# A change to a kernel

A Trainium2 kernel in Tile. Each change is traced through the code before it is run; then its result is given, and at the end why.

## The inputs

From the reference program:

~~~python
D_MODEL = 1024
BATCH = 1
SEQ = 512
DEPTH = 2
N_MIXERS = 2
EPS = 1e-6
HYENA_ORDER = 2
HYENA_EMB_DIM = 33
HYENA_BANDS = (HYENA_EMB_DIM - 1) // 2
HYENA_FILTER_HIDDEN = 64
HYENA_SHORT_CONV = 3
HYENA_FAST_DECAY_PCT = 0.3
HYENA_SLOW_DECAY_PCT = 1.5
HYENA_DECAY_TARGET = 1e-2
HYENA_N_DIRS = 2
MLA_HEADS = 8
QK_NOPE = 128
QK_ROPE = 64
V_HEAD = 128
Q_LORA = 256
KV_LORA = 128
ROPE_THETA = 10000.0
Q_BLOCK = 128
SOFTMAX_SCALE = 1.0 / math.sqrt(QK_NOPE + QK_ROPE)
N_EXPERTS = 16
EXPERT_FF = 1024
EC_CAPACITY_FACTOR = 2
kernel_name = 'hybrid_hyena_mla_ecmoe_encoder'
~~~

The reference program's inputs, by name, type and shape:

~~~text
x: float32 [1, 512, 1024]
c: float32 [1, 1024]
positions: int32 [1, 512]
ada_w: float32 [2, 1024, 6144]
ada_b: float32 [2, 6144]
norm_mix_g: float32 [2, 1024]
norm_ffn_g: float32 [2, 1024]
hy_w_in: float32 [1, 1024, 3072]
hy_b_in: float32 [1, 3072]
hy_conv_w: float32 [1, 3, 3072]
hy_conv_b: float32 [1, 3072]
hy_f_w1: float32 [1, 33, 64]
hy_f_b1: float32 [1, 64]
hy_f_w2: float32 [1, 64, 64]
hy_f_b2: float32 [1, 64]
hy_f_w3: float32 [1, 64, 2048]
hy_f_freq: float32 [1, 64]
hy_f_bias: float32 [1, 1, 1024]
hy_w_out: float32 [1, 1024, 1024]
hy_b_out: float32 [1, 1024]
mla_w_in: float32 [1, 1024, 448]
mla_q_norm_g: float32 [1, 256]
mla_w_qb: float32 [1, 256, 1536]
mla_kv_norm_g: float32 [1, 128]
mla_w_kvb: float32 [1, 128, 2048]
mla_w_out: float32 [1, 1024, 1024]
moe_w_router: float32 [2, 1024, 16]
moe_w_gate: float32 [2, 16, 1024, 1024]
moe_w_up: float32 [2, 16, 1024, 1024]
moe_w_down: float32 [2, 16, 1024, 1024]
final_norm_g: float32 [1024]
~~~

## The kernel

This version passes the check below. Parts that the changes do not touch are left out, as marked.

~~~python
import math
from contextlib import ExitStack
import concourse.bass as bass
import concourse.tile as tile
# ... lines 5 to 10 stand in the diff
AF = mybir.ActivationFunctionType
OP = mybir.AluOpType
AX = mybir.AxisListType
P = 128
D = 1024
T = 512
NC = T // P
KD = D // P
HL = 512
EPS = 1e-6
NE = 16
CAP = 64
FF = 1024
HEADS = 8
SM_SCALE = 1.0 / math.sqrt(192.0)
TWO_PI = 2.0 * math.pi
MAGIC = 12582912.0
PI_A = 6.28125
PI_B = 0.0019340515136718750
PI_C = TWO_PI - PI_A - PI_B
def build(tc, ins, out, dbg=None):
    nc = tc.nc
    ctx = ExitStack()
    with ctx:
        _build(ctx, tc, nc, ins, out, dbg)
# ... lines 36 to 50 stand in the diff
        return psp.tile([P, HL], FT, name=name, tag="bk")
    def tap(name, ap):
        if dbg and name in dbg:
            nc.sync.dma_start(dbg[name], ap)
    def dram(name):
# ... lines 56 to 61 stand in the diff
    wf = sm.tile([P, 2, 64], FT, name="wf")
    V.memset(wf, 0.0)
    load(wf[0:33, 0, :], dram("hy_f_w1")[0])
    load(wf[0:64, 1, :], dram("hy_f_w2")[0])
    fb = sm.tile([64, 3], FT, name="fb")
    with nc.allow_non_contiguous_dma(reason="small columns"):
        for i, n in enumerate(("hy_f_b1", "hy_f_b2", "hy_f_freq")):
            load(fb[:, i:i + 1], dram(n)[0].rearrange("(p o) -> p o", o=1))
    v2 = t2("v2", [P, P])
    load(v2[0:8], dram("c")[0].rearrange("(a p) -> a p", p=P))
    load(v2[8:24], dram("norm_mix_g").rearrange("l (a p) -> (l a) p", p=P))
    load(v2[24:40], dram("norm_ffn_g").rearrange("l (a p) -> (l a) p", p=P))
    load(v2[40:42], dram("mla_q_norm_g")[0].rearrange("(a p) -> a p", p=P))
    load(v2[42:43], dram("mla_kv_norm_g")[0].rearrange("(a p) -> a p", p=P))
    v3 = t2("v3", [P, P])
    load(v3[4:100], dram("ada_b").rearrange("l (a p) -> (l a) p", p=P))
    pos_i = sm.tile([4, P], I32, name="pos_i")
    load(pos_i, dram("positions")[0].rearrange("(a p) -> a p", p=P))
    V.tensor_copy(v3[0:4], pos_i)
    v1 = t2("v1", [P, P])
    load(v1[0:24], dram("hy_b_in")[0].rearrange("(a p) -> a p", p=P))
    load(v1[24:96], dram("hy_conv_w")[0].rearrange("w (a p) -> (w a) p", p=P))
    load(v1[96:120], dram("hy_conv_b")[0].rearrange("(a p) -> a p", p=P))
    fbias = t4([P, D], "fbias")
    load(fbias[0:1], dram("hy_f_bias")[0])
    tq = sm.tile([P, 4], FT, name="tq")
    load(tq, dram("k_tq"))
    dl = t4([P, D], "dl")
    load(dl, dram("k_delta").rearrange("(o n) -> o n", o=1).to_broadcast([P, D]))
    w3s = slot([P, 2048], "w3s")
    V.memset(w3s, 0.0)
    load(w3s[0:64, :], dram("hy_f_w3")[0])
    dft = slot([P, 4, 4, P], "dft")
    load(dft, dram("k_dft").rearrange("s r q m -> q s r m"))
    Cm, Sm, IC, IS = (dft[:, i] for i in range(4))
    ada_q = []
    ada_acc = {}
    def ada_load(l, g, k):
        w_v = dram("ada_w")[l].rearrange("(k p) n -> p k n", p=P)
        w = slot([P, 2048], "ada_w")
        load(w, w_v[:, k, g * 2048:(g + 1) * 2048])
        ada_q.append((l, g, k, w))
    for k in range(4):
        ada_load(0, 0, k)
    x_sb = per.tile([P, NC, D], FT, name="x_sb")
# ... lines 107 to 116 left out
    ident = per.tile([P, P], FT, name="ident")
# ... lines 118 to 121 left out
    G.iota(iota1, pattern=[[1, CAP]], base=1, channel_multiplier=0, allow_small_or_imprecise_dtypes=True)
# ... lines 123 to 125 left out
    G.iota(tri, pattern=[[1, P]], base=0, channel_multiplier=-1, allow_small_or_imprecise_dtypes=True)
    V.tensor_scalar(tri, tri, 0.0, None, op0=OP.is_ge)
# ... lines 128 to 131 left out
    Sn = t2("Sn", [P, 4, P])
# ... lines 133 to 145 left out
    b_in = cols1[:, 0:24]
    cw = [cols1[:, 24 + 24 * i:48 + 24 * i] for i in range(3)]
    cb = cols1[:, 96:120]
    gmix = [cols2[:, 8 + 8 * l:16 + 8 * l] for l in range(2)]
    gffn = [cols2[:, 24 + 8 * l:32 + 8 * l] for l in range(2)]
# ... lines 151 to 153 left out
    mods = {}
    def ada_step():
# ... lines 156 to 159 left out
        for j in range(4):
            TE.matmul(acc[32 * j:32 * j + 32, :], csr[:, k, :], w[:, j * HL:(j + 1) * HL],
                      start=(k == 0), stop=(k == KD - 1))
        if k == KD - 1:
            row = t2("adarow")
            S.copy(row, acc)
            return lambda: ada_cols(l, g, row)
        return None
    def ada_cols(l, g, row):
        pt = bank("adat")
        for i in range(4):
            TE.transpose(pt[:, i * P:(i + 1) * P], row[:, i * P:(i + 1) * P], ident)
        col = per.tile([P, 4, 4], FT, name=f"mod{l}{g}")
        o = l * 48 + g * 16
        V.tensor_add(col, pt.rearrange("p (i j x) -> p j i x", i=4, x=32)[:, :, :, 0],
                     ab[:, o:o + 16].rearrange("p (j i) -> p j i", i=4))
        mods[l, g] = col.rearrange("p j i -> p (j i)")
    def bcast_cols(col8):
        dst = per.tile([P, D], FT, name="gbc", tag="gbc")
        for h in range(2):
            pb = bank("bc")
            for i in range(4):
                k = h * 4 + i
                dg = sm.tile([P, P], FT, name="dgp", tag="dgp", bufs=2)
                V.tensor_scalar(dg, ident, col8[:, k:k + 1], None, op0=OP.mult)
                TE.matmul(pb[:, i * P:(i + 1) * P], ones, dg, start=True, stop=True)
            S.copy(dst[:, h * HL:(h + 1) * HL], pb)
        return dst
    def scale_cols(col8, g, name):
        a = per.tile([P, KD], FT, name=name)
        V.scalar_tensor_tensor(a, col8, 1.0, g, op0=OP.add, op1=OP.mult)
        return a
    def rstd_of(src, n, width, name):
        ss = sm.tile([P, n], FT, name=name + "_ss")
        for c in range(n):
            scr = t2("scr").bitcast(BF16)
            S.activation(scr[:, 0:width], src(c), AF.Square, accum_out=ss[:, c:c + 1])
        r = sm.tile([P, n], FT, name=name + "_r")
        V.tensor_scalar(r, ss, 1.0 / width, EPS, op0=OP.mult, op1=OP.add)
        G.tensor_tensor(r, r, half[:, 0:n], op=OP.pow)
        return r
    def diags(r, n):
        dg = t2("dg", [P, 4, P])
        for c in range(n):
# ... lines 204 to 223 stand in the diff
        V.tensor_scalar(kf, kf, MAGIC, None, op0=OP.add)
        V.tensor_scalar(kf, kf, -MAGIC, None, op0=OP.add)
        V.scalar_tensor_tensor(dst, kf, -PI_A, a, op0=OP.mult, op1=OP.add)
        V.scalar_tensor_tensor(dst, kf, -PI_B, dst, op0=OP.mult, op1=OP.add)
        if shift:
            V.tensor_scalar(dst, dst, shift, None, op0=OP.add)
        V.scalar_tensor_tensor(dst, kf, -PI_C, dst, op0=OP.mult, op1=OP.add)
        V.tensor_scalar(dst, dst, math.pi, -math.pi, op0=OP.min, op1=OP.max)
    cur = zf
    for i in range(2):
        pb = bank("f")
        TE.matmul(pb[0:64, :], wf[:, i, :], cur, start=True, stop=True)
        ang = t2("fang")
        V.tensor_scalar(ang[0:64], pb[0:64, :], fb[:, i:i + 1], fb[:, 2:3], op0=OP.add, op1=OP.mult)
        red = t2("fred")
        reduce_angle(red[0:64], ang[0:64], 0.0, [64, HL])
        cur = t2("fh")
        V.memset(cur, 0.0)
        S.activation(cur[0:64], red[0:64], AF.Sin)
    S.activation(csr, cols2[:, 0:8, None].to_broadcast([P, KD, 32]), AF.Silu)
    hfb = [[slot([P, 4, HL], f"hfb{d}{h}") for h in range(2)] for d in range(2)]
    for r in range(4):
        dec = t4([P, D], "dec")
        S.activation(dec, dl, AF.Exp, scale=tq[:, r:r + 1])
        for h in range(2):
            sl = slice(h * HL, (h + 1) * HL)
            pair = []
            for d in range(2):
                pb = bank("f3")
                TE.matmul(pb, cur[:, r * P:(r + 1) * P], w3s[:, d * D + h * HL:d * D + (h + 1) * HL], start=True, stop=True)
                dst = t2("fd") if r % 2 == 0 else hfb[d][h][:, r, :]
                V.tensor_mul(dst, pb, dec[:, sl])
                pair.append(dst)
            if r == 0:
                V.tensor_add(pair[0][0:1], pair[0][0:1], fbias[0:1, sl])
                V.memset(pair[1][0:1], 0.0)
            if r % 2 == 0:
                G.tensor_tensor(hfb[0][h][:, r, :], pair[0], pair[1], op=OP.add)
                V.tensor_tensor(hfb[1][h][:, r, :], pair[0], pair[1], op=OP.subtract)
        ada_step()
        if r % 2:
# ... lines 265 to 325 stand in the diff
            if fins:
                fins.pop(0)()
            if ada_q:
                f = ada_step()
# ... lines 330 to 421 stand in the diff
        V.tensor_mul(tm, pb, g1bc[:, sl])
        V.tensor_add(x_sb[:, c, sl], x_sb[:, c, sl], tm)
    def load_wo(w_dram):
        w_v = w_dram.rearrange("(k p) n -> p k n", p=P)
        ws = []
        for a in range(4):
            w = slot([P, 2, D], "wo")
# ... lines 429 to 443 stand in the diff
        def __init__(self, l):
            self.items = [(l, n, e, a) for e in range(NE) for n in ("moe_w_gate", "moe_w_up", "moe_w_down") for a in range(4)]
            self.tiles = []
        def fetch(self, n):
            while len(self.tiles) < min(n, len(self.items)):
                l, name, e, a = self.items[len(self.tiles)]
                w = slot([P, 2, FF], "w")
                load(w, dram(name)[l, e].rearrange("(k p) n -> p k n", p=P)[:, 2 * a:2 * a + 2, :])
                self.tiles.append(w)
        def get(self, e, m):
            self.fetch((e * 3 + m + 1) * 4)
            ts = self.tiles[(e * 3 + m) * 4:(e * 3 + m) * 4 + 4]
            return lambda k: ts[k // 2][:, k % 2, :]
    def moe_prep(l, A2, B2):
        wra = t2("wra", [P, KD, 32])
        V.memset(wra, 0.0)
        TT(wra[:, :, 0:NE], wrs[:, l], A2[:, :, None].to_broadcast([P, KD, NE]), op=OP.mult)
        B2r = t4([P, KD, P], "B2r")
        V.tensor_copy(B2r, B2[:, :, None].to_broadcast([P, KD, P]))
        pbz = bank("rb")
        for k in range(KD):
            TE.matmul(pbz[:, 0:NE], B2r[:, k, :], wrs[:, l, k, :], start=(k == 0), stop=(k == KD - 1))
        rb = sm.tile([P, NE], FT, name="rbias")
        V.tensor_copy(rb, pbz[:, 0:NE])
        return wra, rb
    def x1T_chunk(xT, ss, c):
        for kh in range(2):
            pt = bank("x1t")
            for i in range(4):
                k = kh * 4 + i
                TE.transpose(pt[:, i * P:(i + 1) * P], x_sb[:, c, k * P:(k + 1) * P], ident)
            (V.tensor_copy if kh else S.copy)(xT[kh][:, :, c * P:(c + 1) * P], pt.rearrange("p (i q) -> p i q", i=4))
        scr = t2("scr").bitcast(BF16)
        S.activation(scr[:, 0:D], x_sb[:, c, :], AF.Square, accum_out=ss[:, c:c + 1])
    def rstd_fin(ss):
        r = sm.tile([P, NC], FT, name="xn_r")
# ... lines 480 to 486 stand in the diff
        for rr in range(2):
            for j in range(4):
                k = rr * 4 + j
                TE.matmul(pl[32 * j:32 * j + 32, :], wra[:, k, :], xT[k // 4][:, k % 4, :], start=(rr == 0), stop=(rr == 1))
        part = t2("lpart")
        V.tensor_copy(part, pl)
        pl2 = bank("lg2")
        for c in range(NC):
            TE.matmul(pl2[:, c * NE:(c + 1) * NE], part[:, c * P:(c + 1) * P], sel16, start=True, stop=True)
        lg = sm.tile([P, NC, NE], FT, name="lgt")
        for c in range(NC):
            V.scalar_tensor_tensor(lg[:, c, :], pl2[:, c * NE:(c + 1) * NE], r[:, c:c + 1], rb, op0=OP.mult, op1=OP.add)
        mx = sm.tile([P, NC], FT, name="lmx")
        V.tensor_reduce(out=mx, in_=lg, op=OP.max, axis=AX.X)
        TT(lg, lg, mx[:, :, None].to_broadcast([P, NC, NE]), op=OP.subtract)
        S.activation(lg, lg, AF.Exp)
        V.tensor_reduce(out=mx, in_=lg, op=OP.add, axis=AX.X)
        V.reciprocal(mx, mx)
        TT(lg, lg, mx[:, :, None].to_broadcast([P, NC, NE]), op=OP.mult)
        pa = bank("aff")
        for c in range(NC):
            TE.transpose(pa[0:NE, c * P:(c + 1) * P], lg[:, c, :], ident)
# ... lines 509 to 514 stand in the diff
            V.match_replace(out=aff[0:NE], in_to_replace=v8, in_values=aff[0:NE], imm_value=-1.0)
        V.tensor_scalar(aff[0:NE], aff[0:NE], 0.0, None, op0=OP.is_lt)
        pm = bank("pm")
        for c in range(NC):
            TE.transpose(pm[:, c * NE:(c + 1) * NE], aff[0:NE, c * P:(c + 1) * P], ident[0:NE, 0:NE])
        mT = sm.tile([P, NC, NE], FT, name="mT")
        mTf = mT.rearrange("p c e -> p (c e)")
        V.tensor_copy(mTf, pm[:, 0:NC * NE])
        pf = bank("pf")
        TE.matmul(pf[:, 0:NC * NE], tri, mTf, start=True, stop=False)
        for c in range(1, NC):
            TE.matmul(pf[:, c * NE:NC * NE], ones, mTf[:, 0:(NC - c) * NE], start=False, stop=(c == NC - 1))
        sv = sm.tile([P, NC, NE], FT, name="sv")
        V.tensor_mul(sv.rearrange("p c e -> p (c e)"), pf[:, 0:NC * NE], mTf)
        xn = [slot([P, 2, D], "xn2") for _ in range(2)]
        for c in range(NC):
            S.activation(xn[c // 2][:, c % 2, :], x_sb[:, c, :], AF.Copy, scale=r[:, c:c + 1])
        gb = []
        def gather(pr):
            ohT = t2("ohT", [P, NC, 2, CAP])
            TT(ohT, iota1[:, None, None, :].to_broadcast([P, NC, 2, CAP]),
               sv[:, :, 2 * pr:2 * pr + 2, None].to_broadcast([P, NC, 2, CAP]), op=OP.is_equal)
            xs = t4([P, KD, P], "xs")
            for kh in range(2):
                pg = bank("pg")
                for i in range(4):
                    k = kh * 4 + i
# ... lines 542 to 544 left out
                for i in range(4):
                    k = kh * 4 + i
                    if i % 2:
                        V.tensor_scalar(xs[:, k, :], pg[:, i * P:(i + 1) * P], A2[:, k:k + 1], B2[:, k:k + 1], op0=OP.mult, op1=OP.add)
                    else:
                        S.activation(xs[:, k, :], pg[:, i * P:(i + 1) * P], AF.Identity, bias=B2[:, k:k + 1], scale=A2[:, k:k + 1])
            return ohT, xs
        def scatter_hots(pr, ohT):
            og = t4([P, NC, 3, CAP], "og")
            TT(og[:, :, 0:2], ohT, lg[:, :, 2 * pr:2 * pr + 2, None].to_broadcast([P, NC, 2, CAP]), op=OP.mult)
            V.tensor_copy(og[:, :, 2], og[:, :, 0])
            oh = []
            for sw in range(2):
                po = bank("oh")
# ... lines 559 to 578 left out
        def hid_T(sg):
# ... lines 580 to 582 left out
            hT = t2("hT", [P, 4, 2, CAP])
            S.copy(hT.rearrange("p i f c -> p (i f c)"), ph)
            return hT
        def down(e, q, hT, pye):
            wd = ws.get(e, 2)
            for k in range(KD):
                f, i = divmod(k, 4)
                for dh in range(2):
                    po = 64 * (q ^ dh)
                    TE.matmul(pye[dh][po:po + 64, :], hT[:, i, f, :], wd(k)[:, dh * HL:(dh + 1) * HL],
                              start=(k == 0), stop=(k == KD - 1))
        def scatter(pye, oh, last):
            yes = []
            for dh in range(2):
                ye = t2("ye")
                V.tensor_mul(ye, pye[dh], gb[0][:, dh * HL:(dh + 1) * HL])
                yes.append(ye)
            for c in range(NC):
                for dh in range(2):
                    pb = bank("sc")
                    TE.matmul(pb, oh[dh][:, c * P:(c + 1) * P], yes[dh], start=True, stop=True)
                    sl = slice(dh * HL, (dh + 1) * HL)
                    V.tensor_add(x_sb[:, c, sl], x_sb[:, c, sl], pb)
# ... lines 606 to 608 left out
        gb.append(bcast_cols(g2))
        for pr in range(NE // 2):
            ohT, xs = cur_g
            pye = [bank("pye") for _ in range(2)]
# ... lines 613 to 616 left out
            hT = hid_T(sg)
            down(2 * pr, 0, hT, pye)
            sg = gate_up(2 * pr + 1, xs, 1)
            hT = hid_T(sg)
            down(2 * pr + 1, 1, hT, pye)
            lastc = None
            if pr + 1 == NE // 2:
                ss = sm.tile([P, NC], FT, name="xss", tag="xss", bufs=2)
                def lastc(c):
                    scr = t2("scr").bitcast(BF16)
                    S.activation(scr[:, 0:D], x_sb[:, c, :], AF.Square, accum_out=ss[:, c:c + 1])
# ... lines 628 to 638 stand in the diff
    G.tensor_mul(bo, bo, g1bc)
    for c in range(NC):
        G.tensor_add(x_sb[:, c, :], x_sb[:, c, :], bo)
# ... lines 642 to 676 stand in the diff
    angf = ang.rearrange("p c f -> p (c f)")
    rot = t2("rot", [P, 2, NC, 32])
    sn, co = rot[:, 0], rot[:, 1]
    for dst, sh in ((sn, 0.0), (co, math.pi / 2)):
# ... lines 681 to 694 stand in the diff
    dq = diags(rq, NC)
    lat = slot([P, 3, T], "lat")
    for i in (2, 0, 1):
        pt = bank("lat")
        for c in range(NC):
            TE.matmul(pt[:, c * P:(c + 1) * P], a_sb[:, c, i * P:(i + 1) * P], (dq, dq, dk)[i][:, c, :], start=True, stop=True)
        V.tensor_scalar(lat[:, i, :], pt, (gq[:, 0:1], gq[:, 1:2], gkv)[i], None, op0=OP.mult)
    def rope(dst, src, n, c):
        cb_ = co[:, c, None, None, :].to_broadcast([P, n, 2, 32])
        sb_ = sn[:, c, None, None, :].to_broadcast([P, n, 2, 32])
        tc_, ts_ = t2("rc", [P, HL // 64, 2, 32]), t2("rs", [P, HL // 64, 2, 32])
        TT(tc_[:, 0:n], src, cb_, op=OP.mult)
# ... lines 707 to 712 stand in the diff
        for h in range(2):
# ... lines 714 to 726 stand in the diff
        for k in range(2):
            pe_v = wqs[k].rearrange("p (h x) -> p h x", x=192)[:, :, 128:192]
# ... lines 729 to 758 stand in the diff
    LOOK = 2
# ... lines 760 to 769 stand in the diff
        pe = t2("pe")
        S.activation(pe, pb, AF.Exp, scale=SM_SCALE, bias=st[:, 0:1], accum_out=st[:, 1:2])
        V.reciprocal(st[:, 2:3], st[:, 1:2])
        V.tensor_scalar(pe, pe, st[:, 2:3], None, op0=OP.mult)
        return pe
    def probs_T(i, pe):
        hd, qc = divmod(i, NC)
        if qc == 0:
            pTs[hd] = slot([P, NC, T], "pT")
        pt = bank("pt")
        for kc in range(NC):
            TE.transpose(pt[:, kc * P:(kc + 1) * P], pe[:, kc * P:(kc + 1) * P], ident)
        V.tensor_copy(pTs[hd][:, :, qc * P:(qc + 1) * P], pt.rearrange("p (i q) -> p i q", i=4))
    def values(hd):
# ... lines 784 to 796 stand in the diff
            probs_T(j, pes.pop(j))
# ... lines 798 to 808 stand in the diff
    load(fg, dram("final_norm_g").rearrange("(o n) -> o n", o=1).to_broadcast([P, D]))
    rf = rstd_fin(ss)
    o_v = out[0].rearrange("(c p) d -> p c d", p=P)
    for c in range(NC):
        V.scalar_tensor_tensor(x_sb[:, c, :], x_sb[:, c, :], rf[:, c:c + 1], fg, op0=OP.mult, op1=OP.mult)
        load(o_v[:, c], x_sb[:, c])
def shape_constants():
    import numpy as np
    f32 = np.float32
    L = T
    th = math.pi * (2 * np.arange(P) + 1) / 1024.0
# ... lines 820 to 830 left out
    order = n.reshape(-1)
    k_zf = np.ascontiguousarray(z[order].T)
    lo = math.log(1e-2) / 0.3
    hi = math.log(1e-2) / 1.5
    k_delta = np.abs(np.linspace(lo, hi, D, dtype=f32))
    k_tq = np.ascontiguousarray(-t[n].T)
    k_invf = (f32(10000.0) ** (-np.arange(0, 64, 2, dtype=f32) / f32(64))).astype(f32)
    return {"k_dft": k_dft, "k_zf": k_zf, "k_delta": k_delta, "k_tq": k_tq, "k_invf": k_invf}
_INS = ['x', 'c', 'positions', 'ada_w', 'ada_b', 'norm_mix_g', 'norm_ffn_g', 'hy_w_in', 'hy_b_in', 'hy_conv_w',
        'hy_conv_b', 'hy_f_w1', 'hy_f_b1', 'hy_f_w2', 'hy_f_b2', 'hy_f_w3', 'hy_f_freq', 'hy_f_bias', 'hy_w_out',
        'hy_b_out', 'mla_w_in', 'mla_q_norm_g', 'mla_w_qb', 'mla_kv_norm_g', 'mla_w_kvb', 'mla_w_out',
# ... lines 842 to 858 left out
~~~

## The check

Each version is built for the chip and then run in the instruction-level simulator with its race detector on. The run must end, and the outputs must be finite and agree with the reference within bounds. A version can fail by a data race, a semaphore race, a deadlock, NaN or inf, wrong values, a read of memory that it has not written, or a refusal by the build. The simulator fills memory that was never written with NaN and refuses most reads of bytes that still belong to an earlier tile. Tile gives a tile its slot at its first write; tiles of one tag take their slots in the order in which the code first writes them, while other ready work may be reordered; a deadlock over slots is found when the kernel is built.

## Change 1, to the kernel above

~~~diff
--- before.py
+++ after.py
@@ -5,6 +5,7 @@
 from concourse import mybir
 from concourse.masks import make_identity
 FT = mybir.dt.float32
+FR = mybir.dt.float32r
 BF16 = mybir.dt.bfloat16
 I32 = mybir.dt.int32
 U32 = mybir.dt.uint32
@@ -36,15 +37,15 @@
 def _build(ctx, tc, nc, I, out, dbg):
     V, S, G, TE = nc.vector, nc.scalar, nc.gpsimd, nc.tensor
     per = ctx.enter_context(tc.tile_pool(name="per", bufs=1))
-    big = ctx.enter_context(tc.tile_pool(name="big", bufs=18))
-    med = ctx.enter_context(tc.tile_pool(name="med", bufs=3))
-    t2p = ctx.enter_context(tc.tile_pool(name="t2p", bufs=11))
+    big = ctx.enter_context(tc.tile_pool(name="big", bufs=17))
+    med = ctx.enter_context(tc.tile_pool(name="med", bufs=4))
+    t2p = ctx.enter_context(tc.tile_pool(name="t2p", bufs=12))
     sm = ctx.enter_context(tc.tile_pool(name="sm", bufs=1))
     psp = ctx.enter_context(tc.tile_pool(name="psp", bufs=8, space=bass.MemoryType.PSUM))
-    def slot(shape, name):
-        return big.tile(shape, FT, name=name, tag="S")
-    def t2(name, shape=None):
-        return t2p.tile(shape or [P, HL], FT, name=name, tag="t2")
+    def slot(shape, name, dt=FT):
+        return big.tile(shape, dt, name=name, tag="S")
+    def t2(name, shape=None, dt=FT):
+        return t2p.tile(shape or [P, HL], dt, name=name, tag="t2")
     def t4(shape, name):
         return med.tile(shape, FT, name=name, tag="t4")
     def bank(name="bk"):
@@ -56,6 +57,15 @@
         return I[name]
     TT = V.tensor_tensor
     load = nc.sync.dma_start
+    def split(hi, lo, src):
+        S.copy(hi, src)
+        TT(lo, src, hi.bitcast(FT), op=OP.subtract)
+    def mm3(ps, terms):
+        n = len(terms)
+        for i, (ah, al, bh, bl) in enumerate(terms):
+            TE.matmul(ps, ah, bh, start=(i == 0), stop=False)
+            TE.matmul(ps, ah, bl, start=False, stop=False)
+            TE.matmul(ps, al, bh, start=False, stop=(i == n - 1))
     zf = t2("zf")
     V.memset(zf, 0.0)
     load(zf[0:33, :], dram("k_zf"))
@@ -204,20 +214,16 @@
             V.tensor_scalar(dg[:, c, :], ident, r[:, c:c + 1], None, op0=OP.mult)
         return dg
     def normed_T(A, B, dg):
-        hs = []
-        for kh in range(2):
-            hT = slot([P, 4, T], "hmT")
-            hs.append(hT)
-            for i in range(4):
-                k = kh * 4 + i
-                pt = bank("hmt")
-                for c in range(NC):
-                    TE.matmul(pt[:, c * P:(c + 1) * P], x_sb[:, c, k * P:(k + 1) * P], dg[:, c, :], start=True, stop=True)
-                if k % 2:
-                    V.tensor_scalar(hT[:, i, :], pt, A[:, k:k + 1], B[:, k:k + 1], op0=OP.mult, op1=OP.add)
-                else:
-                    S.activation(hT[:, i, :], pt, AF.Identity, bias=B[:, k:k + 1], scale=A[:, k:k + 1])
-        return lambda k: hs[k // 4][:, k % 4, :]
+        hi = [slot([P, 4, T], "hmh", FR) for _ in range(2)]
+        lo = [slot([P, 4, T], "hml", FR) for _ in range(2)]
+        for k in range(KD):
+            pt = bank("hmt")
+            for c in range(NC):
+                TE.matmul(pt[:, c * P:(c + 1) * P], x_sb[:, c, k * P:(k + 1) * P], dg[:, c, :], start=True, stop=True)
+            full = t2("hmf")
+            V.tensor_scalar(full, pt, A[:, k:k + 1], B[:, k:k + 1], op0=OP.mult, op1=OP.add)
+            split(hi[k // 4][:, k % 4, :], lo[k // 4][:, k % 4, :], full)
+        return lambda k: (hi[k // 4][:, k % 4, :], lo[k // 4][:, k % 4, :])
     def reduce_angle(dst, a, shift, shape):
         kf = t2("kf")[0:shape[0], 0:shape[1]]
         V.tensor_scalar(kf, a, 1.0 / TWO_PI, shift / TWO_PI, op0=OP.mult, op1=OP.add)
@@ -265,61 +271,60 @@
             ada_step()
     NQ = 4
     QW = D // NQ
-    def butterflies(E, dst):
-        e = [E(r) for r in range(4)]
-        ab_, cd = [], []
-        for i, o in ((0, ab_), (1, cd)):
-            cp = t2("ecp")
-            S.copy(cp, e[i + 2])
-            for op in (OP.add, OP.subtract):
-                t = t2("bf", [P, 2, QW])
-                TT(t.rearrange("p s n -> p (s n)"), e[i], cp, op=op)
-                o.append(t)
-        (a, bb), (c, d) = ab_, cd
-        TT(dst[:, 0], a, c, op=OP.add)
-        TT(dst[:, 1], a, c, op=OP.subtract)
+    def butterflies(b01, b23, dst):
+        cp = t2("ecp")
+        S.copy(cp, b23)
+        sm_, df = t2("bsum", [P, 2, 2, P]), t2("bdif", [P, 2, 2, P])
+        TT(sm_.rearrange("p a s n -> p (a s n)"), b01, cp, op=OP.add)
+        TT(df.rearrange("p a s n -> p (a s n)"), b01, cp, op=OP.subtract)
+        TT(dst[:, 0], sm_[:, 0], sm_[:, 1], op=OP.add)
+        TT(dst[:, 1], sm_[:, 0], sm_[:, 1], op=OP.subtract)
+        bb, d = df[:, 0], df[:, 1]
         TT(dst[:, 2, 0], bb[:, 0], d[:, 1], op=OP.subtract)
         TT(dst[:, 2, 1], bb[:, 1], d[:, 0], op=OP.add)
         TT(dst[:, 3, 0], bb[:, 0], d[:, 1], op=OP.add)
         TT(dst[:, 3, 1], bb[:, 1], d[:, 0], op=OP.subtract)
     Ks = []
-    def filter_quarter(q):
-        h, o = divmod(q * QW, HL)
-        sl = slice(o, o + QW)
-        def EK(r):
+    def filter_chunk(ch):
+        h, o = divmod(ch * P, HL)
+        sl = slice(o, o + P)
+        if ch % 2 == 0:
+            Ks.append(slot([P, 2, 4, 2, P], "K"))
+        pbs = [bank("ek") for _ in range(2)]
+        for r in range(4):
             rb = (4 - r) % 4
-            pb = bank("ek")
+            pc_, ps_ = (pbs[r // 2][:, (r % 2) * 256 + j * P:(r % 2) * 256 + (j + 1) * P] for j in range(2))
             if r % 2 == 0:
-                TE.matmul(pb[:, 0:QW], Cm[:, r, :], hfb[0][h][:, r, sl], start=True, stop=True)
-                TE.matmul(pb[:, QW:], Sm[:, r, :], hfb[1][h][:, r, sl], start=True, stop=True)
+                TE.matmul(pc_, Cm[:, r, :], hfb[0][h][:, r, sl], start=True, stop=True)
+                TE.matmul(ps_, Sm[:, r, :], hfb[1][h][:, r, sl], start=True, stop=True)
             else:
-                TE.matmul(pb[:, 0:QW], Cm[:, r, :], hfb[0][h][:, r, sl], start=True, stop=False)
-                TE.matmul(pb[:, 0:QW], Cm[:, rb, :], hfb[1][h][:, rb, sl], start=False, stop=True)
-                TE.matmul(pb[:, QW:], Sm[:, r, :], hfb[0][h][:, r, sl], start=True, stop=False)
-                TE.matmul(pb[:, QW:], Sn[:, rb, :], hfb[1][h][:, rb, sl], start=False, stop=True)
-            return pb
-        kt = slot([P, 4, 2, QW], f"K{q}")
-        butterflies(EK, kt)
-        Ks.append(kt)
-    filter_quarter(0)
+                TE.matmul(pc_, Cm[:, r, :], hfb[0][h][:, r, sl], start=True, stop=False)
+                TE.matmul(pc_, Cm[:, rb, :], hfb[1][h][:, rb, sl], start=False, stop=True)
+                TE.matmul(ps_, Sm[:, r, :], hfb[0][h][:, r, sl], start=True, stop=False)
+                TE.matmul(ps_, Sn[:, rb, :], hfb[1][h][:, rb, sl], start=False, stop=True)
+        butterflies(pbs[0], pbs[1], Ks[-1][:, ch % 2])
+    filter_chunk(0)
+    filter_chunk(1)
     ada_step()
-    filter_quarter(1)
+    filter_chunk(2)
     fin = ada_step()
     r0 = rstd_of(lambda c: x_sb[:, c, :], NC, D, "xn")
     dg0 = diags(r0, NC)
-    filter_quarter(2)
+    filter_chunk(3)
     fin()
     sh1, sc1 = mods[0, 0][:, 0:8], mods[0, 0][:, 8:16]
     A1 = scale_cols(sc1, gmix[0], "A1")
-    filter_quarter(3)
+    for ch in range(4, KD):
+        filter_chunk(ch)
+    w1b = per.tile([P, 24], FT, name="w1b")
+    V.tensor_mul(w1b, cw[1], b_in)
+    V.tensor_add(w1b, w1b, cb)
     win_v = dram("hy_w_in")[0].rearrange("(k p) n -> p k n", p=P)
     def load_win(col):
         w = slot([P, KD, QW], "win")
         load(w, win_v[:, :, col:col + QW])
         return w
-    def load_quarter(q):
-        return [load_win(o + q * QW) for o in (2 * D, D, 0)]
-    todo = [(0, 1, k) for k in range(KD)] + [(0, 2, k) for k in range(KD)] + [(1, g, k) for g in range(3) for k in range(KD)]
+    todo = [(0, g, k) for g in (1, 2) for k in range(KD)]
     fins = []
     def fill(n):
         for _ in range(n):
@@ -330,92 +335,104 @@
                 if f:
                     fins.append(f)
     def conv_chunk(w, wi, cc, dst):
+        ws = slot([P, 2, KD, P], "wsp", FR)
+        split(ws[:, 0], ws[:, 1], w[:, :, wi * P:(wi + 1) * P])
         pb = bank("u")
-        for k in range(KD):
-            TE.matmul(pb, w[:, k, wi * P:(wi + 1) * P], hm(k), start=(k == 0), stop=(k == KD - 1))
+        mm3(pb, [(ws[:, 0, k], ws[:, 1, k], *hm(k)) for k in range(KD)])
         pd = t2("pad", [P, T + 2])
         G.memset(pd[:, 0:T + 2:T + 1], 0.0)
         S.activation(pd[:, 1:T + 1], pb, AF.Identity, bias=b_in[:, cc:cc + 1])
-        V.tensor_scalar(dst, pd[:, 1:T + 1], cw[1][:, cc:cc + 1], cb[:, cc:cc + 1], op0=OP.mult, op1=OP.add)
+        S.activation(dst, pb, AF.Identity, bias=w1b[:, cc:cc + 1], scale=cw[1][:, cc:cc + 1])
         V.scalar_tensor_tensor(dst, pd[:, 0:T], cw[0][:, cc:cc + 1], dst, op0=OP.mult, op1=OP.add)
         V.scalar_tensor_tensor(dst, pd[:, 2:T + 2], cw[2][:, cc:cc + 1], dst, op0=OP.mult, op1=OP.add)
-    def z_T(zt, z, i):
+    def z_T(z):
         pz = bank("pz")
         zv = z.rearrange("p (q r) -> p r q", r=4)
         for r in range(4):
             TE.transpose(pz[:, r * P:(r + 1) * P], zv[:, r, :], ident)
-        S.copy(zt[:, :, i * P:(i + 1) * P], pz.rearrange("p (r q) -> p r q", r=4))
-    def z_dft(q, zt):
-        def EZ(r):
-            pb = bank("ez")
-            TE.matmul(pb[:, 0:QW], Cm[:, r, :], zt[:, r, :], start=True, stop=True)
-            TE.matmul(pb[:, QW:], Sm[:, r, :], zt[:, r, :], start=True, stop=True)
-            return pb
-        Pz = slot([P, 4, 2, QW], "Pz")
-        butterflies(EZ, Pz)
-        K = Ks[q]
-        M = slot([P, 4, 2, QW], "Mz")
-        Y = slot([P, 4, 2, QW], "Yz")
+        zt = t2("zt", [P, 4, P])
+        S.copy(zt.rearrange("p r n -> p (r n)"), pz)
+        return zt
+    def z_dft(ch, zt):
+        pbs = [bank("ez") for _ in range(2)]
+        for r in range(4):
+            for j, M in ((0, Cm), (1, Sm)):
+                o = (r % 2) * 256 + j * P
+                TE.matmul(pbs[r // 2][:, o:o + P], M[:, r, :], zt[:, r, :], start=True, stop=True)
+        Pz = t4([P, 4, 2, P], "Pz")
+        butterflies(pbs[0], pbs[1], Pz)
+        K = Ks[ch // 2][:, ch % 2]
+        M = t4([P, 4, 2, P], "Mz")
+        Y = t4([P, 4, 2, P], "Yz")
         TT(M, Pz, K, op=OP.mult)
         TT(Y[:, :, 0], M[:, :, 0], M[:, :, 1], op=OP.subtract)
         TT(M[:, :, 0], Pz[:, :, 0], K[:, :, 1], op=OP.mult)
         TT(M[:, :, 1], Pz[:, :, 1], K[:, :, 0], op=OP.mult)
         TT(Y[:, :, 1], M[:, :, 0], M[:, :, 1], op=OP.add)
-        Sg = M
+        Sg, Gz = M, Pz
         TT(Sg[:, 0::2], Y[:, 0::2], Y[:, 1::2], op=OP.add)
         TT(Sg[:, 1::2], Y[:, 0::2], Y[:, 1::2], op=OP.subtract)
-        TT(Y[:, 0], Sg[:, 0], Sg[:, 2], op=OP.add)
-        TT(Y[:, 2], Sg[:, 0], Sg[:, 2], op=OP.subtract)
-        TT(Y[:, 1, 0], Sg[:, 1, 0], Sg[:, 3, 1], op=OP.add)
-        TT(Y[:, 1, 1], Sg[:, 1, 1], Sg[:, 3, 0], op=OP.subtract)
-        TT(Y[:, 3, 0], Sg[:, 1, 0], Sg[:, 3, 1], op=OP.subtract)
-        TT(Y[:, 3, 1], Sg[:, 1, 1], Sg[:, 3, 0], op=OP.add)
-        return Y
-    def inverse(Gq, ch):
-        i = ch % 2
+        gt = TT if ch >= 6 else G.tensor_tensor
+        gt(Gz[:, 0], Sg[:, 0], Sg[:, 2], op=OP.add)
+        gt(Gz[:, 2], Sg[:, 0], Sg[:, 2], op=OP.subtract)
+        gt(Gz[:, 1, 0], Sg[:, 1, 0], Sg[:, 3, 1], op=OP.add)
+        gt(Gz[:, 1, 1], Sg[:, 1, 1], Sg[:, 3, 0], op=OP.subtract)
+        gt(Gz[:, 3, 0], Sg[:, 1, 0], Sg[:, 3, 1], op=OP.subtract)
+        gt(Gz[:, 3, 1], Sg[:, 1, 1], Sg[:, 3, 0], op=OP.add)
+        return Gz
+    yTs = []
+    def inverse(ch, Gz, x0):
         py = bank("py")
         for r in range(4):
             for g, M in ((0, IC), (1, IS)):
-                TE.matmul(py[:, r * P:(r + 1) * P], Gq[:, r, g, i * P:(i + 1) * P], M[:, r, :],
-                          start=(g == 0), stop=(g == 1))
-        yv = yT[ch // 4][:, ch % 4, :].rearrange("p (q r) -> p r q", r=4)
-        V.tensor_mul(yv, py.rearrange("p (r q) -> p r q", r=4), yv)
-    wq_next = load_quarter(0)
+                TE.matmul(py[:, r * P:(r + 1) * P], Gz[:, r, g], M[:, r, :], start=(g == 0), stop=(g == 1))
+        xv = x0.rearrange("p (q r) -> p r q", r=4)
+        TT(xv, py.rearrange("p (r q) -> p r q", r=4), xv, op=OP.mult)
+        split(yTs[ch // 2][:, ch % 2, 0], yTs[ch // 2][:, ch % 2, 1], x0)
+    raws = {}
+    order = [(o, q) for q in range(NQ) for o in (2, 1, 0)]
+    def fetch_raw(n):
+        while len(raws) < min(n, len(order)):
+            o, q = order[len(raws)]
+            raws[o, q] = load_win(o * D + q * QW)
+            for _ in range(1 + len(raws) % 2):
+                if todo and len(raws) > 2:
+                    ada_load(*todo.pop(0))
+    fetch_raw(2)
     hm = normed_T(A1, sh1, dg0)
-    yT = [slot([P, 4, T], f"yT{i}") for i in range(2)]
     pend = []
     for q in range(NQ):
-        wv, wx, w0 = wq_next
-        for a in todo[10 * q:10 * q + 5]:
-            ada_load(*a)
-        if q + 1 < NQ:
-            wq_next = load_quarter(q + 1)
-        for a in todo[10 * q + 5:10 * q + 10]:
-            ada_load(*a)
-        zt = t4([P, 4, QW], "zt")
-        zq = []
+        zs, x0s = [], []
+        for i in range(2):
+            fetch_raw(3 * q + 2 + i)
+            ch = 2 * q + i
+            cv = t2("cv")
+            conv_chunk(raws[2, q], i, 16 + ch, cv)
+            if pend and q + 1 == NQ:
+                inverse(*pend.pop(0))
+            fill(1)
+            cx = t2("cx")
+            fetch_raw(3 * q + 3 + i)
+            conv_chunk(raws[1, q], i, 8 + ch, cx)
+            V.tensor_mul(cv, cv, cx)
+            zs.append(cv)
+            if pend:
+                inverse(*pend.pop(0))
+            if i:
+                zt = z_T(zs[0])
+            fill(1)
         for i in range(2):
             ch = 2 * q + i
-            cv = t2("cv")
-            conv_chunk(wv, i, 16 + ch, cv)
-            if zq:
-                z_T(*zq.pop())
+            fetch_raw(3 * q + 4 + i)
+            x0 = t2("x0")
+            conv_chunk(raws[0, q], i, ch, x0)
+            Gz = z_dft(ch, zt)
+            if i == 0:
+                zt = z_T(zs[1])
+            if i:
+                yTs.append(slot([P, 2, 2, T], "yT", FR))
+            pend.append((ch, Gz, x0))
             fill(1)
-            cx = t2("cx")
-            conv_chunk(wx, i, 8 + ch, cx)
-            z = t2("z")
-            V.tensor_mul(z, cv, cx)
-            zq.append((zt, z, i))
-            if pend:
-                inverse(pend[0], ch - 2)
-            fill(1)
-        conv_chunk(w0, 0, 2 * q, yT[q // 2][:, (2 * q) % 4, :])
-        z_T(*zq.pop())
-        fill(2)
-        Gq = z_dft(q, zt)
-        conv_chunk(w0, 1, 2 * q + 1, yT[q // 2][:, (2 * q + 1) % 4, :])
-        fill(2)
-        pend = [Gq]
     def add_gated(c, h, pb, g1bc):
         sl = slice(h * HL, (h + 1) * HL)
         tm = t2("tm")
@@ -429,15 +446,41 @@
             load(w, w_v[:, 2 * a:2 * a + 2, :])
             ws.append(w)
         return ws
-    def out_proj(lhs, ws, g1bc, after):
-        for c in range(NC):
-            for h in range(2):
+    def split_wo(ws):
+        wh, wl = [], []
+        for w in ws:
+            h, lo = slot([P, 2, D], "woh", FR), slot([P, 2, D], "wol", FR)
+            split(h, lo, w)
+            wh.append(h)
+            wl.append(lo)
+        return wh, wl
+    def out_proj(lhs, ws, g1bc, mid, after):
+        wh, wl = ws
+        def term(k, c, h):
+            ah, al = lhs(k)
+            cs_, hs_ = slice(c * P, (c + 1) * P), slice(h * HL, (h + 1) * HL)
+            return ah[:, cs_], al[:, cs_], wh[k // 2][:, k % 2, hs_], wl[k // 2][:, k % 2, hs_]
+        def part(pb, c, h, ks):
+            for k in ks:
+                ah, al, bh, bl = term(k, c, h)
+                TE.matmul(pb, ah, bh, start=(k == 0), stop=False)
+                TE.matmul(pb, ah, bl, start=False, stop=False)
+                TE.matmul(pb, al, bh, start=False, stop=(k == KD - 1))
+        ch = [(c, h) for c in range(NC) for h in range(2)]
+        first = {}
+        for c, h in ch[:4]:
+            first[c, h] = bank("po")
+            part(first[c, h], c, h, range(KD - 2))
+        mid()
+        for c, h in ch:
+            if (c, h) in first:
+                pb = first[c, h]
+                part(pb, c, h, range(KD - 2, KD))
+            else:
                 pb = bank("po")
-                for k in range(KD):
-                    TE.matmul(pb, lhs(k)[:, c * P:(c + 1) * P], ws[k // 2][:, k % 2, h * HL:(h + 1) * HL],
-                              start=(k == 0), stop=(k == KD - 1))
-                add_gated(c, h, pb, g1bc)
-            if c:
+                part(pb, c, h, range(KD))
+            add_gated(c, h, pb, g1bc)
+            if c and h:
                 after(c - 1)
         after(NC - 1)
     class WeightStream:
@@ -480,7 +523,7 @@
         V.tensor_scalar(r, ss, 1.0 / D, EPS, op0=OP.mult, op1=OP.add)
         G.tensor_tensor(r, r, half[:, 0:NC], op=OP.pow)
         return r
-    def moe(l, A2, B2, g2, prep, xT, ss, ws):
+    def moe(l, A2, B2, g2, prep, xT, ss, ws, window=None):
         wra, rb = prep
         r = rstd_fin(ss)
         pl = bank("lg")
@@ -509,6 +552,8 @@
         aff = t2("aff")
         V.tensor_copy(aff[0:NE], pa[0:NE, :])
         tap(f"aff{l}", aff[0:NE])
+        if window:
+            window()
         for i in range(CAP // 8):
             v8 = sm.tile([NE, 8], FT, name="v8", bufs=2)
             V.max(out=v8, in_=aff[0:NE])
@@ -628,11 +673,12 @@
             scatter(pye, oh, lastc)
             cur_g = nxt
         return ss
-    wos = load_wo(dram("hy_w_out")[0])
+    while todo:
+        ada_load(*todo.pop(0))
+    wos = split_wo(load_wo(dram("hy_w_out")[0]))
     stream0 = WeightStream(0)
-    for f in fins:
-        f()
-    fins.clear()
+    while ada_q or fins:
+        fill(1)
     g1bc = bcast_cols(mods[0, 1][:, 0:8])
     bo = t4([P, D], "bo")
     load(bo, dram("hy_b_out").to_broadcast([P, D]))
@@ -642,35 +688,43 @@
     A2 = scale_cols(mods[0, 2][:, 0:8], gffn[0], "A2")
     B2 = mods[0, 1][:, 8:16]
     prep = moe_prep(0, A2, B2)
-    while ada_q:
-        fill(1)
-    fill(1)
-    inverse(pend[0], 6)
-    inverse(pend[0], 7)
-    tap("yT", yT[0])
-    stream0.fetch(10)
     xT = [slot([P, 4, T], "x1T") for _ in range(2)]
+    stream0.fetch(5)
+    for k in range(KD):
+        ada_load(1, 0, k)
     ss = sm.tile([P, NC], FT, name="xss", tag="xss", bufs=2)
-    out_proj(lambda k: yT[k // 4][:, k % 4, :], wos, g1bc, lambda c: x1T_chunk(xT, ss, c))
+    def last_inverses():
+        while pend:
+            inverse(*pend.pop(0))
+    out_proj(lambda k: (yTs[k // 2][:, k % 2, 0], yTs[k // 2][:, k % 2, 1]), wos, g1bc, last_inverses,
+             lambda c: x1T_chunk(xT, ss, c))
     tap("x1", x_sb)
-    ss = moe(0, A2, B2, mods[0, 2][:, 8:16], prep, xT, ss, stream0)
+    def ada_window():
+        while ada_q or fins:
+            fill(1)
+    ss = moe(0, A2, B2, mods[0, 2][:, 8:16], prep, xT, ss, stream0, ada_window)
     tap("x2", x_sb)
-    m10, m11, m12 = (mods[1, g] for g in range(3))
+    m10 = mods[1, 0]
     A1b = scale_cols(m10[:, 8:16], gmix[1], "A1b")
-    A2b = scale_cols(m12[:, 0:8], gffn[1], "A2b")
-    B2b = m11[:, 8:16]
     win1 = []
     for a in range(2):
         w = slot([P, 4, 448], "mwin")
         load(w, dram("mla_w_in")[0].rearrange("(k p) n -> p k n", p=P)[:, 4 * a:4 * a + 4, :])
         win1.append(w)
+    for k in range(3):
+        ada_load(1, 1, k)
+    wkv = slot([P, 2048], "mwkv")
+    load(wkv, dram("mla_w_kvb")[0])
     wqs = []
     for a in range(2):
         w = slot([P, 1536], "mwq")
         load(w, dram("mla_w_qb")[0][a * P:(a + 1) * P, :])
         wqs.append(w)
-    wkv = slot([P, 2048], "mwkv")
-    load(wkv, dram("mla_w_kvb")[0])
+    todo = [(1, 1, k) for k in range(3, KD)] + [(1, 2, k) for k in range(KD)]
+    def ada_more(n):
+        for _ in range(n):
+            if todo:
+                ada_load(*todo.pop(0))
     ang = t2("ang", [P, NC, 32])
     for c in range(NC):
         V.tensor_scalar(ang[:, c, :], ivf, pos_c[:, c:c + 1], None, op0=OP.mult)
@@ -681,14 +735,21 @@
         df = dst.rearrange("p c f -> p (c f)")
         reduce_angle(df, angf, sh, [P, NC * 32])
         S.activation(df, df, AF.Sin)
-    g1bc = bcast_cols(m11[:, 0:8])
-    hm = normed_T(A1b, m10[:, 0:8], diags(rstd_fin(ss), NC))
+    win_s = []
+    for w in win1:
+        h, lo = slot([P, 4, 448], "mwh", FR), slot([P, 4, 448], "mwl", FR)
+        split(h, lo, w)
+        win_s.append((h, lo))
+    dg1 = diags(rstd_fin(ss), NC)
+    fill(3)
+    hm = normed_T(A1b, m10[:, 0:8], dg1)
+    ada_more(5)
     a_sb = slot([P, NC, 448], "a_sb")
     for c in range(NC):
         pb = bank("a")
-        for k in range(KD):
-            TE.matmul(pb[:, 0:448], hm(k)[:, c * P:(c + 1) * P], win1[k // 4][:, k % 4, :], start=(k == 0), stop=(k == KD - 1))
+        mm3(pb[:, 0:448], [(*(t[:, c * P:(c + 1) * P] for t in hm(k)), *(t[:, k % 4, :] for t in win_s[k // 4])) for k in range(KD)])
         S.copy(a_sb[:, c, :], pb[:, 0:448])
+        fill(1)
     rk = rstd_of(lambda c: a_sb[:, c, 256:384], NC, 128, "kv")
     rq = rstd_of(lambda c: a_sb[:, c, 0:256], NC, 256, "q")
     dk = diags(rk, NC)
@@ -707,6 +768,7 @@
         TT(ts_[:, 0:n], src, sb_, op=OP.mult)
         TT(dst[:, :, 0], tc_[:, 0:n, 0], ts_[:, 0:n, 1], op=OP.subtract)
         TT(dst[:, :, 1], tc_[:, 0:n, 1], ts_[:, 0:n, 0], op=OP.add)
+    fill(2)
     vt = [slot([P, 2, D], "vt") for _ in range(2)]
     wv_v = wkv.rearrange("p (h s x) -> p h s x", h=8, s=2)[:, :, 1, :]
     for c in range(NC):
@@ -714,13 +776,11 @@
             pb = bank("v")
             TE.matmul(pb.rearrange("p (h x) -> p h x", x=P), lat[:, 2, c * P:(c + 1) * P], wv_v[:, 4 * h:4 * h + 4, :], start=True, stop=True)
             S.copy(vt[c // 2][:, c % 2, h * HL:(h + 1) * HL], pb)
-    kp2 = t4([P, 2, T], "kp2")
-    V.memset(kp2, 0.0)
     kr = t2("kr", [P, NC, 2, 2, 32])
     for c in range(NC):
         rope(kr[:, c, 0:1], a_sb[:, c, 384:448].rearrange("p (n s f) -> p n s f", n=1, s=2), 1, c)
         V.tensor_copy(kr[:, c, 1], kr[:, c, 0])
-    qpT = slot([P, 4, T], "qpT")
+    qps = [slot([P, 4, T], "qps", FR) for _ in range(2)]
     qrs = []
     for c in range(NC):
         pb = bank("qpe")
@@ -729,30 +789,40 @@
             TE.matmul(pb.rearrange("p (h x) -> p h x", x=64), lat[:, k, c * P:(c + 1) * P], pe_v, start=(k == 0), stop=(k == 1))
         qr = t2("qr", [P, 8, 2, 32])
         rope(qr, pb.rearrange("p (n s f) -> p n s f", s=2, f=32), 8, c)
-        qrs.append(qr)
+        qd = t4([P, 8, 2, 64], "qd")
+        S.copy(qd, qr.rearrange("p n s f -> p n (s f)")[:, :, None, :].to_broadcast([P, 8, 2, 64]))
+        qrs.append(qd)
     def head_qk(hd):
-        qn, kn = t2("qn"), t2("kn")
+        res = []
         pb = bank("qn")
         for k in range(2):
             TE.matmul(pb, wqs[k][:, hd * 192:hd * 192 + 128], lat[:, k, :], start=(k == 0), stop=(k == 1))
-        S.copy(qn, pb)
+        res.append(pb)
         pb = bank("kn")
         TE.matmul(pb, wkv[:, hd * 256:hd * 256 + 128], lat[:, 2, :], start=True, stop=True)
-        S.copy(kn, pb)
-        return qn, kn
+        res.append(pb)
+        out_ = []
+        for pb in res:
+            h, lo = t2("qkh", None, FR), t2("qkl", None, FR)
+            split(h, lo, pb)
+            out_ += [h, lo]
+        return out_
     hqk = {0: head_qk(0)}
     pk = bank("kpe")
     for c in range(NC):
         TE.transpose(pk[:, c * P:(c + 1) * P], kr[:, c].rearrange("p n s f -> p (n s f)"), ident)
-    V.tensor_copy(kp2[0:64, 0, :], pk[0:64, :])
-    V.tensor_copy(kp2[64:128, 1, :], pk[64:128, :])
+    kph, kpl = t2("kph", None, FR), t2("kpl", None, FR)
+    split(kph, kpl, pk)
     for c in range(NC):
-        pt = bank("qpt")
-        qf = qrs[c].rearrange("p n s f -> p (n s f)")
-        for i in range(4):
-            TE.transpose(pt[:, i * P:(i + 1) * P], qf[:, i * P:(i + 1) * P], ident)
-        V.tensor_copy(qpT[:, :, c * P:(c + 1) * P], pt.rearrange("p (i q) -> p i q", i=4))
-    oT = [slot([P, 4, T], "oT") for _ in range(2)]
+        for g in range(2):
+            pt = bank("qpt")
+            for i in range(4):
+                TE.transpose(pt[:, i * P:(i + 1) * P], qrs[c][:, 4 * g + i].rearrange("p a f -> p (a f)"), ident)
+            dst = qps[g][:, :, c * P:(c + 1) * P]
+            pv = pt.rearrange("p (i q) -> p i q", i=4)
+            S.copy(dst, pv)
+            TT(dst[64:128], pv[64:128], dst[64:128].bitcast(FT), op=OP.subtract)
+    oT = []
     wos = load_wo(dram("mla_w_out")[0])
     stream1 = WeightStream(1)
     pTs = {}
@@ -760,10 +830,14 @@
     def scores(i):
         hd, qc = divmod(i, NC)
         qs = slice(qc * P, (qc + 1) * P)
-        qn, kn = hqk[hd]
+        qh, ql, kh, kl = hqk[hd]
         pb = bank("s")
-        TE.matmul(pb, qn[:, qs], kn, start=True, stop=False)
-        TE.matmul(pb, qpT[:, hd // 2, qs], kp2[:, hd % 2, :], start=False, stop=True)
+        qp = qps[hd // 4][:, hd % 4, qs]
+        TE.matmul(pb, qh[:, qs], kh, start=True, stop=False)
+        TE.matmul(pb, qh[:, qs], kl, start=False, stop=False)
+        TE.matmul(pb, ql[:, qs], kh, start=False, stop=False)
+        TE.matmul(pb, qp, kph, start=False, stop=False)
+        TE.matmul(pb, qp, kpl, start=False, stop=True)
         st = sm.tile([P, 3], FT, name="st", bufs=4)
         V.tensor_reduce(out=st[:, 0:1], in_=pb, op=OP.max, axis=AX.X)
         V.tensor_scalar(st[:, 0:1], st[:, 0:1], -SM_SCALE, None, op0=OP.mult)
@@ -784,13 +858,18 @@
         po = bank("o")
         for kc in range(NC):
             TE.matmul(po, vt[kc // 2][:, kc % 2, hd * P:(hd + 1) * P], pTs[hd][:, kc, :], start=(kc == 0), stop=(kc == NC - 1))
-        S.copy(oT[hd // 4][:, hd % 4, :], po)
+        if hd % 2 == 0:
+            oT.append(slot([P, 2, 2, T], "oT", FR))
+        split(oT[-1][:, hd % 2, 0], oT[-1][:, hd % 2, 1], po)
     pes = {}
     n = HEADS * NC
     for i in range(n + LOOK + 1):
         if i < n:
             if i % NC == 2 and i // NC + 1 < HEADS:
                 hqk[i // NC + 1] = head_qk(i // NC + 1)
+            if i % 2:
+                ada_more(1)
+                fill(1)
             pes[i] = scores(i)
         j = i - LOOK
         if 0 <= j < n:
@@ -798,11 +877,20 @@
         j -= 1
         if j >= 0 and j % NC == NC - 1:
             values(j // NC)
+    while todo or ada_q or fins:
+        ada_more(1)
+        fill(1)
+    m11, m12 = mods[1, 1], mods[1, 2]
+    A2b = scale_cols(m12[:, 0:8], gffn[1], "A2b")
+    B2b = m11[:, 8:16]
+    wos = split_wo(wos)
+    g1bc = bcast_cols(m11[:, 0:8])
     prep = moe_prep(1, A2b, B2b)
-    stream1.fetch(14)
     xT = [slot([P, 4, T], "x1T") for _ in range(2)]
+    stream1.fetch(10)
     ss = sm.tile([P, NC], FT, name="xss", tag="xss", bufs=2)
-    out_proj(lambda k: oT[k // 4][:, k % 4, :], wos, g1bc, lambda c: x1T_chunk(xT, ss, c))
+    out_proj(lambda k: (oT[k // 2][:, k % 2, 0], oT[k // 2][:, k % 2, 1]), wos, g1bc, lambda: None,
+             lambda c: x1T_chunk(xT, ss, c))
     tap("x3", x_sb)
     ss = moe(1, A2b, B2b, m12[:, 8:16], prep, xT, ss, stream1)
     fg = t4([P, D], "fg")
~~~

### Trace

1. Hunks in order.
- `FR` = float32r is added.
- Pools: big 18→17, med 3→4, t2p 11→12; `slot`/`t2` take a dtype.
- `split` (ScalarE copy into FR `hi`, VectorE subtract into FR `lo`) and `mm3` (three matmuls per term) are added.
- `normed_T` returns hi/lo: four S slots and a t2 `full` per k.
- `butterflies`/`filter_chunk` work per 128 channels, two banks each; `Ks` has four slots; `w1b` is new; `todo` has 16 entries.
- `conv_chunk` splits weights into a slot `wsp`; `dst` is first written by ScalarE from PSUM.
- `z_T`, `z_dft`: t2 `zt`, t4 `Pz`/`Mz`/`Yz`, GpSimd butterflies; `inverse` writes `yTs`; `fetch_raw`; new q loop.
- `split_wo` (8 slots); `out_proj` holds four banks open across `mid()`.
- `moe` gains `window`; ada loads and `fill` calls move.
- MLA: `win_s`, `qps`, t4 `qd`, split q/k, `kph`/`kpl`, five score matmuls, `oT` list, prefetch counts.

2. Space. Old: 18×8 + 3×4 + 12 or fewer t2 buffers of about 2 KiB. The change is −8 KiB (big), +4 KiB (med), +2056 B padded (t2), +96 B (`w1b`). The total shrinks, so SBUF space cannot newly refuse.

3. Operand legality. FR tiles are written only by `S.copy` and `TT`, never by a `load`. The Trainium skill, "DMA: Bandwidth & Descriptors", says a float32r destination makes a DMA a cast, allowed only from GpSimd; `split` keeps the sync queue clear of this. In `split(h, lo, pb)` the `TT` has one PSUM input. In `TT(dst[64:128], pv[64:128], dst[64:128]...)` there is one SBUF input, starting at partition 64. The `gt` operands `Gz`, `Sg` are t4 tiles in SBUF, legal for GpSimd. Both matmul operands are FR in every `mm3`, `part` and score matmul. On engine writes into float32r, the Trainium skill does not say.

4. `filter_chunk` banks. For r=1: `pc_` at columns 256:384 runs start then stop; `ps_` at 384:512 starts only afterwards. The Trainium skill, "PSUM — Partial Sum Buffer", says a starting matmul clears the bank's bits but not data on the quadrants it writes, and that two groups open at once in one bank and quadrant cannot both start. Each group here closes before the next starts. `b01` holds (r0, r1), `b23` holds (r2, r3), so `sm_[:, 0]`=e0+e2 and `sm_[:, 1]`=e1+e3, the old a and c. The maths matches.

5. `w1b` = cw1·b_in + cb, and `dst` = cw1·pb + w1b = cw1·(pb + b_in) + cb. Equal to the removed line.

6. `raws` keys. Order index of (o,q) is 3q+(2−o). q=0, i=0: `fetch_raw(2)` covers `raws[2,0]`; `fetch_raw(3)` covers `raws[1,0]`; `raws[0,0]` at index 2 is present. q=3 needs index 11; `fetch_raw(12)` gives it. Ada loads: for len 3..12 the counts alternate 2,1, which is 15; `while todo` loads the 16th.

7. `yTs` indices. The append happens at i=1 of the second loop of q, so `yTs[q]` exists before `inverse` of 2q and 2q+1 runs in q+1. For q=3, i=0 both pending entries pop (one after the first conv, one after the second); at i=1 `pend` is empty. `part(..., range(KD - 2))` reads `yTs[0..2]`; k=6,7 are read after `mid()` writes `yTs[3]`. All reads follow writes.

8. t4 slots (4) in the q loop. At q=0, `z_dft(0)` takes Pz0, M0, Y0; Pz0 stays live as `Gz`. `z_dft(1)` takes Pz1 (fourth slot), then M1 and Y1 reuse M0 and Y0, freed by the `gt` reads and `Sg` writes. In q=1 both inverses precede `z_dft(2)`. At q=3, Gz6 and Gz7 stay until `last_inverses`. Meanwhile `bo` takes one slot and `B2r` another: four in all. It fits exactly.

9. S slots (17) in the q loop. Long-lived: `dft` 1, `hm` 4, `Ks` 4, so 9. `hfb` (4) is freed by `filter_chunk(7)`, which needs no further slot. At q=0: raws 3–4, one `wsp`, ada 2–3 consumed by `fill(1)` in code order: about 17 at most in code order. Count at q=0, i=1 after `fetch_raw(4)`: 9 + raws 4 + wsp 1 + ada (loaded 3, consumed 2) 1 = 15. At the second loop, `fetch_raw(5)`: raws (2,0),(1,0) are done, so 9+3+1+ada 2 = 15. Later each `yT` arrival is offset by a `Ks` release. The body of `ada_step` (lines 156 to 159) is left out.

10. After the loop. Live: `dft`, `yTs[0..2]` 3, at most one or two ada, `wo` 4, then `split_wo` 8, with each raw freed after its split; `hm` and `Ks` are done; `yTs[3]` is unwritten yet. Peak is 1+3+2+4+2 = 12, rising to 1+3+2+8+1 = 15. The ada tiles are then consumed. Base 12; `stream0.fetch(5)` gives 17. The eight `ada_load(1,0,k)` then wait for slots.

11. Does `yTs[3]` get a slot? It was created earlier but is first written inside `last_inverses`, after those eight ada loads in code order. By the tag rule, its first write follows theirs. The ada tiles need slots; all 17 are held. `dft` frees only after the matmuls of `inverse(6)` and `inverse(7)`. Those need banks only, and `TT(xv, ...)` writes `x0`, so `dft` can free: one slot, taken by ada (1,0,0). That tile is read only in `ada_window`, inside `moe`.

12. What else frees before `yTs[3]` is written? `woh`/`wol` are read by the last `part(pb, c, h, range(KD))`, which needs k=6,7 from `yTs[3]`. `yTs[0..2]` are read by the same late parts. The five stream tiles are read in the expert loop. No holder releases. Recount: dft 1 + yT 3 + wo 8 + stream 5 = 17, with eight ada tiles, `yTs[3]` and two `xT` still demanding. Even counting the ada loads as deferrable, 17 were budgeted as 1+4+8+2 (`xT`) = 15 plus prefetch; with `fetch(5)` the sum including `yTs[3]` and `xT` is 20, or 19 once `dft` goes. The `xT` write for c=0 could wait until `yTs`/`wo` free at the end of `out_proj`, but `yTs[3]` cannot: with first-write order, seven ada loads stand ahead of it with no slot.

13. The cycle: ada load (1,0,1) waits for a slot; slots free only when `out_proj` finishes; `out_proj` needs `yTs[3]`; its first write is ordered behind ada (1,0,7). This holds on every schedule under the stated rule.

14. Remaining places. `qd` uses four t4 slots exactly. `qps` stacks hi on partitions 0:64 and lo on 64:128 against duplicated `kr`, giving (hi+lo)·k. At the second `out_proj`, 4+8+10 = 22 slots exceed 17 too, but the surplus there is prefetch plus `xT`, behind the first fault.

15. Forecast. Values, banks and indices close. The slot cycle of steps 11–13 is met first, at build time, so a deadlock on tag "S" is expected.

Verdict before the run: it deadlocks (chance of passing: 10 in 100).

### Result

The version deadlocked.

~~~text
DeadlockException: Deadlock detected!
Tile dgp_2646 (needed by I-2647, InstTensorScalarPtr from kernel.py::194) is waiting for a slot of tag 'dgp' (without tag= or offset=, a tile's tag is its name) of pool 'sm' (bufs=2); all of that tag's slots are held by dgp_2640, dgp_2643.
Tile ada_w_2149 (needed by I-2150, InstDMACopy from kernel.py::112) is waiting for a slot of tag 'S' of pool 'big' (bufs=17); all of that tag's slots are held by ada_w_2147, w_2137, w_2139, w_2141, w_2143, w_2145, woh_2052, woh_2056, woh_2060, woh_2064, wol_2053, wol_2057, wol_2061, wol_2065, yT_1331, yT_1698, yT_968.
If the tiles on a line above must be live at the same time, raise bufs= for their tag or give some of them another tag.
  line 943, in kernel: with tile.TileContext(nc) as tc:
~~~

## Trying a fix

Steps 11 to 13 found this cycle: `ada_w_2147` is the tile in `dft`'s slot, `ada_w_2149` the load (1,0,1), and `dgp_2646` a line of later work. The repair must put these loads behind the first writes of `yTs[3]` and both `xT`: after `out_proj`.

~~~diff
--- before.py
+++ after.py
@@ -691,6 +691,4 @@
     xT = [slot([P, 4, T], "x1T") for _ in range(2)]
     stream0.fetch(5)
-    for k in range(KD):
-        ada_load(1, 0, k)
     ss = sm.tile([P, NC], FT, name="xss", tag="xss", bufs=2)
     def last_inverses():
@@ -699,4 +697,6 @@
     out_proj(lambda k: (yTs[k // 2][:, k % 2, 0], yTs[k // 2][:, k % 2, 1]), wos, g1bc, last_inverses,
              lambda c: x1T_chunk(xT, ss, c))
+    for k in range(KD):
+        ada_load(1, 0, k)
     tap("x1", x_sb)
     def ada_window():
~~~

Once `dft` goes, 3 `yT`, 8 `woh`/`wol` and 5 `w` leave one slot for `yTs[3]`. `xT` waits for the end of `out_proj`, whose eight banks suffice. Afterwards 5 `w`, 2 `xT` and 8 `ada_w` make 15, and `xn` 17. The second `out_proj` also has surplus loads ahead of `xT`, as the passing kernel had. Tight t2 and S counts in the attention loop, and float32r values, are the remaining risk. Chance of passing: 75 in 100.

The patched version passed the check.

The patched version passed, so the cycle is gone; it was not run on a chip. The patch cures it and gives up only the place of eight loads ahead of `out_proj`. "and both `xT`" is more than needed: the second `out_proj` kept `stream1.fetch(10)`, a surplus ahead of its `xT`, and passed. Only being behind `yTs[3]` is required, and no other place needs mending.

## Why change 1 failed

The check's rule decides it: tiles of one tag are first written in the order in which the code writes them. Before the change, both last inverses and the draining of `ada_q` preceded `stream0.fetch(10)`, and 2 `yT`, 4 `wo`, 10 `w` and 2 `xT` filled exactly the 18 slots, with every ada load drained by then. The change puts eight ada loads, drained only in `ada_window`, ahead of the first write of `yTs[3]`.

On a chip. The build stops while the instructions are being ordered, so no program exists and nothing reaches a chip.

The trace in hindsight. Steps 11 to 13 decided it.

Step 2: its "+2056 B padded" is the unpadded size of `pad`; padded to 32 B it is 2080 B, and the total still shrinks. Step 9, "raws 4 ... = 15": `raws[2, 0]` has had its last read by then, so 3 and 14.

Step 12's reason is incomplete: only `woh`/`wol` index 3 serves k=6,7. The rest stay held because the banks for c=2,3 follow the "x1t" banks of `after(0)`, which need `add_gated` and so `yTs[3]`.

Steps 9 and 11 rested on `ada_step`, whose lines 156 to 159 are left out; `fill` is printed in full. The patched version settles that the build and simulator accept engine writes into float32r and that the t4 count fits. It also settles step 14: the surplus of `stream1.fetch(10)` was kept and does not deadlock, since every tile that the second `out_proj` reads is first written before those loads.

To carry over. When a change moves prefetch loads or delays a tile's first write within one pool tag, list the first writes in code order and count the holders at each. Loads beyond the free slots must not precede a first write that the current holders need in order to be released.
